# A change to a kernel

A Trainium2 kernel in Tile. Each change is traced through the code before it is run; then its result is given, and at the end why.

## The inputs

From the reference program:

~~~python
D_MODEL = 1024
BATCH = 1
SEQ = 512
DEPTH = 1
CHUNK = 64
N_META = 16
HEAD_DIM = 64
D_RW = D_MODEL // 2
H_RW = D_RW // HEAD_DIM
D_FX = D_MODEL // 2
H_FX = D_FX // HEAD_DIM
LORA_W = 64
LORA_A = 64
LORA_G = 128
D_FF = 4 * D_MODEL
QBLK = 128
C_RW = 3 * D_RW + LORA_W + LORA_A + LORA_G
C_FX = 3 * D_FX + H_FX
C_GATE = 2 * D_MODEL
C_IN = C_RW + C_FX + C_GATE
NORM_EPS = 1e-6
GN_EPS = 64e-5
DECAY_OFFSET = 0.5
kernel_name = "rwkv7_fox_gated_hybrid_trunk"
_drawn_inputs = setup_inputs
def setup_inputs(seed: int = 0) -> dict:
    key = jax.random.key(seed)
    ks = jax.random.split(key, 26)
    nrm = lambda k, shape, s: jax.random.normal(k, shape, jnp.float32) * s
    L = DEPTH
    return {
        "x": nrm(ks[0], (BATCH, SEQ, D_MODEL), 1.0),
        "meta": nrm(ks[1], (N_META, D_MODEL), 1.0),
        "norm_mix": 1.0 + nrm(ks[2], (L, D_MODEL), 0.02),
        "w_in": nrm(ks[3], (L, D_MODEL, C_IN), D_MODEL ** -0.5),
        "b_gate": nrm(ks[4], (L, C_GATE), 0.1),
        "b_f": 1.0 + nrm(ks[5], (L, H_FX), 0.5),
        "tm_mu": jax.random.uniform(ks[6], (L, C_RW), jnp.float32),
        "w0": jax.random.uniform(ks[7], (L, D_RW), jnp.float32, -4.0, 1.0),
        "w_lora_up": nrm(ks[8], (L, LORA_W, D_RW), LORA_W ** -0.5),
        "a0": nrm(ks[9], (L, D_RW), 0.1),
        "a_lora_up": nrm(ks[10], (L, LORA_A, D_RW), LORA_A ** -0.5),
        "g_lora_up": nrm(ks[11], (L, LORA_G, D_RW), LORA_G ** -0.5),
        "k_k": 0.85 + nrm(ks[12], (L, D_RW), 0.05),
        "k_a": 1.0 + nrm(ks[13], (L, D_RW), 0.05),
        "r_k": nrm(ks[14], (L, H_RW, HEAD_DIM), 0.1),
        "lnx_g": 1.0 + nrm(ks[15], (L, D_RW), 0.02),
        "lnx_b": nrm(ks[16], (L, D_RW), 0.02),
        "q_gain": 1.0 + nrm(ks[17], (L, HEAD_DIM), 0.02),
        "k_gain": 1.0 + nrm(ks[18], (L, HEAD_DIM), 0.02),
        "w_out_rw": nrm(ks[19], (L, D_RW, D_MODEL), D_RW ** -0.5),
        "w_out_fx": nrm(ks[20], (L, D_FX, D_MODEL), D_FX ** -0.5),
        "w_o": nrm(ks[21], (L, D_MODEL, D_MODEL), D_MODEL ** -0.5),
        "norm_mlp": 1.0 + nrm(ks[22], (L, D_MODEL), 0.02),
        "w_up": nrm(ks[23], (L, D_MODEL, D_FF), D_MODEL ** -0.5),
        "w_down": nrm(ks[24], (L, D_FF, D_MODEL), D_FF ** -0.5),
    }
def setup_inputs(seed=0):
    import zlib
    import numpy as np
    out = dict(_drawn_inputs(seed))
    spreads = {}
    factors = {'norm_mix': 3.954,
     'b_gate': 3.612,
     'a0': 4.921,
     'k_k': 64.0,
     'k_a': 3.592,
     'lnx_g': 186.686,
     'lnx_b': 196.254,
     'q_gain': 38.164,
     'k_gain': 38.022,
     'norm_mlp': 12.945}
    for name, (base, spread) in spreads.items():
        noise = np.random.default_rng([zlib.crc32(name.encode()), seed]).standard_normal(out[name].shape)
        drawn = base * np.exp(spread * noise) if base else spread * noise
        out[name] = __import__('jax').numpy.asarray(drawn.astype(out[name].dtype))
    for name, factor in factors.items():
        out[name] = (out[name] * factor).astype(out[name].dtype)
    return out
~~~

## The kernel

This version passes the check below. Parts that the changes do not touch are left out, as marked.

~~~python
import bisect
import math
from contextlib import ExitStack, nullcontext
import concourse.bass as bass
import concourse.tile as tile
from concourse import mybir
from concourse._compat import with_exitstack
F32 = mybir.dt.float32
F32R = mybir.dt.float32r
BF16 = mybir.dt.bfloat16
I32 = mybir.dt.int32
AF = mybir.ActivationFunctionType
ALU = mybir.AluOpType
AX = mybir.AxisListType
PSUM = bass.MemoryType.PSUM
# ... lines 16 to 18 left out
S = 512
TP = 576
PADT = TP - T
NCH = 9
# ... lines 23 to 27 left out
SLOTS = ("L0", "L1", "bkT", "Bm")
# ... lines 29 to 47 left out
def bc(ap, dim, n):
    shape = list(ap.shape)
    shape.insert(dim, n)
    return ap.unsqueeze(dim).to_broadcast(shape)
class Clock:
# ... lines 53 to 67 left out
    def ready(self, *aps):
        return max([self.w.get(a.tensor.name, 0.0) for a in aps] + [0.0])
    def book(self, eng, at, cost):
        sp = self.spans.setdefault(eng, [])
        for j in range(max(bisect.bisect_left(sp, (at, at)) - 1, 0), len(sp)):
            if sp[j][0] - at >= cost or (self.urgent and sp[j][0] > at):
                break
            at = max(at, sp[j][1])
        bisect.insort(sp, (at, at + cost))
        return at
    def read(self):
        new = self.nc.cur_bb.bb.instructions[self.seen:]
        self.seen += len(new)
        for x in new:
            outs = [o.bass_ap for o in x.outs if hasattr(o, "bass_ap")]
            ins = [o.bass_ap for o in x.ins if hasattr(o, "bass_ap")]
            if not outs:
                continue
            for o in outs:
                t = o.tensor
                if hasattr(t, "cap_key") and t.name not in self.free:
                    ring, n = self.rings.setdefault(str(t.cap_key).rsplit("_", 2)[0], []), t.tag_meta.bufs
                    self.free[t.name] = self.last(ring[-n]) if len(ring) >= n else 0.0
                    ring.append(t.name)
            names = [a.tensor.name for a in ins]
            out = outs[0].tensor.name
            eng = "Pool" if out.startswith("wlo") else str(x.engine).split(".")[-1]
            def cols(a):
# ... lines 96 to 107 stand in the diff
                self.pe = end = max(self.pe, deps) + cost
            else:
                size = max([cols(a) for a in outs + (ins if "Reduce" in str(x.opcode) else [])])
                if eng in self.RATE and "DMA" not in str(x.opcode):
                    fixed, per = self.RATE[eng]
                    end = self.book(eng, max(deps, self.last(out)), fixed + per * size) + fixed + per * size
                else:
                    cost = 0.3 + size * 128 * 4 / 2.0e5
                    end = self.book("DMA", max(deps, self.last(out)), cost) + cost + 2.0
            for o in outs:
# ... lines 118 to 122 left out
class Turns:
# ... lines 124 to 130 left out
    def run(self):
        ck = self.clock
        while self.streams:
# ... lines 134 to 137 left out
            at = next((i for i, t in enumerate(times) if t + self.ROOM[self.streams[i][0]] <= ck.pe + ck.SLACK), None)
            if at is None:
                at = min(range(len(times)), key=lambda i: times[i])
                assert times[at] < math.inf, "no stream can go on"
                ck.pe = max(ck.pe, times[at])
            s = self.streams[at]
            ck.urgent = 0 <= s[0] < 2
            with self.tc.high_priority() if ck.urgent else nullcontext():
# ... lines 146 to 149 left out
            ck.read()
@with_exitstack
def kernel_body(ctx, tc, ht, x, win, par, cst, gain, lora, wout, wo, wup, wdn, out, dbg=None):
    nc = tc.nc
    dbg = dbg or {}
    mm = nc.tensor.matmul
    act = nc.scalar.activation
    V, G, A = nc.vector, nc.gpsimd, nc.scalar
    def dump(name, ap):
        if name in dbg:
            nc.sync.dma_start(dbg[name], ap)
# ... lines 161 to 167 stand in the diff
    pr1 = cp.tile([128, 14], F32, name="pr1")
    prh = cp.tile([128, 4, 4], F32, name="prh")
    qg8 = cp.tile([128, 1], F32, name="qg8")
    eps = cp.tile([128, 1], F32, name="eps")
    even = cp.tile([128, 2], F32, name="even")
    smask = cp.tile([128, NCH, 64], BF16, name="smask")
    def rsqrt(x, pool, tag, shape, iters=3):
        y = pool.tile(shape, F32, name=tag + "y", tag=tag + "y")
# ... lines 176 to 187 left out
    def load_h(src, low, tag, bufs):
        raw = wp.tile([128, 512], F32, name=tag + "raw", bufs=bufs[0])
        asked.append(nc.sync.dma_start(raw, src))
        hi = wp.tile([128, 512], F32R, name=tag + "hi", bufs=bufs[1])
        lo = wp.tile([128, 512], F32R, name=tag + "lo", bufs=bufs[2])
        casts.append((A.copy(hi, raw), low.tensor_tensor(lo, raw, hi.bitcast(F32), ALU.subtract)))
        return hi, lo
    def load_w(src, low=(V, V)):
        return [load_h(src[:, 512 * j:512 * j + 512], low[j], "w", (4, 4, 4)) for j in range(2)]
# ... lines 197 to 214 left out
    def split(hi, lo, x):
        return A.copy(hi, x), V.tensor_tensor(lo, x, hi.bitcast(F32), ALU.subtract)
    def passes(w, x):
        return ((w[0], x[0]), (w[0], x[1]), (w[1], x[0]))
    yp = ctx.enter_context(tc.tile_pool(name="yp", bufs=1))
    kp = ctx.enter_context(tc.tile_pool(name="kp", bufs=1))
# ... lines 221 to 224 left out
    with ExitStack() as st:
# ... lines 226 to 228 left out
        def psm(name="psm"):
            return ps.tile([128, 512], F32, name=name, tag="sm", bufs=4)
# ... lines 231 to 233 left out
        rp = st.enter_context(tc.tile_pool(name="rp", bufs=1))
        def tshift(blk, dst, tag="tm"):
            tm = rp.tile([128, 1 + T], F32, name="tm", tag=tag)
            V.memset(tm[:, 0:1], 0.0)
            def evac(po, sl):
                act(tm[:, sl.start + 1:sl.stop + 1], po, AF.Copy, scale=pr[:, C_MU + blk:C_MU + blk + 1])
                return V.scalar_tensor_tensor(dst[:, sl], po, pr1[:, blk:blk + 1], tm[:, sl], ALU.mult, ALU.add)
            return evac
        V.memset(eps, 1e-6)
        tiny = rp.tile([128, 1], F32, name="tiny")
        primed, last = {}, {}
        ck = Clock(nc)
# ... lines 246 to 248 left out
        fF = kp.tile([8, T], F32, name="fF", tag="Bm", bufs=2)
# ... lines 250 to 252 left out
        lfs = [rp.tile([128, TP], F32, name=f"lf{i}", tag=("okk", "orr")[i]) for i in range(2)]
        lf, gf = (x[:, :T] for x in lfs)
        with tc.tile_pool(name="xp", bufs=2) as xp:
            ones = xp.tile([128, 128], F32, name="ones", bufs=1)
            V.memset(ones, 1.0)
            xt = [yp.tile([128, KB, HT], F32, name=f"xt{t}", tag=("y_rw", "y_fx")[t]) for t in range(2)]
# ... lines 259 to 270 left out
            nc.sync.dma_start(cs, cst)
# ... lines 272 to 282 left out
            rss = [xp.tile([128, HT], F32, name="rs", bufs=2) for t in range(2)]
# ... lines 284 to 307 left out
            def products(t, c):
                for q, po in enumerate(pos[t]):
                    for k in range(2 * c, 2 * c + 2):
                        i = 2 * q + k // 4
                        for n, (a, b) in enumerate(passes((ohi[i], olo[i]), U)):
                            mm(po, a[:, 128 * (k % 4):128 * (k % 4) + 128], b[:, k, tks[t]], start=k + n == 0, stop=k == 7 and n == 2)
            ET = mybir.EngineType
            with tc.manual_schedule(engines={ET.PE, ET.Activation, ET.DVE, ET.Pool}):
                V.memset(wf, 0.0)
                V.tensor_tensor(wf[:, :, :8], pr[:, C_FL:].rearrange("p (a b) -> p a b", b=8), bc(pr[:, C_GN:C_GN + 8], 2, 8), ALU.mult)
                V.tensor_scalar(pr1, pr[:, C_MU:C_MU + 14], -1.0, 1.0, ALU.mult, ALU.add)
                warm = psm("warm")
                for i in range(8):
                    mm(warm[:, :128], ones, ones, start=True, stop=True)
                col = [[psm(name)[:, :HT] for name in ("pss", "pf")] for t in range(2)]
                pos = [[ppj(tag)[:, :HT] for tag in tags] for tags in (("pj", "pj"), ("ch", "py"))]
                for c in range(4):
                    square(0, c)
                    for k in range(2):
                        mm(col[0][0], ones, sqs[0, c][:, k, :], start=c + k == 0, stop=c + k == 4)
# ... lines 328 to 351 left out
                A.copy(part[0], col[1][0])
                products(0, 0)
                col[1][0] = psm("pss")[:, :HT]
                mm(col[1][0], ones, part[0], start=True, stop=True)
# ... lines 356 to 378 left out
                for c in range(4):
                    products(1, c)
                    if c < 2:
                        A.copy(part[1 + c], col[c][1])
# ... lines 383 to 389 left out
                V.tensor_reduce(pick, ident.rearrange("p (g a) -> p a g", g=4)[:, :8, :], AX.X, ALU.add)
                for t in range(2):
                    pf = psm("pf")[:8, :HT]
                    mm(pf, pick, part[1 + t], start=True, stop=True)
# ... lines 394 to 397 left out
        y_rw = yp.tile([128, 4, S], F32, name="y_rw")
# ... lines 399 to 402 left out
        V.tensor_scalar(prh[:, 3, :], pr[:, C_KA:C_KA + 4], -0.5, 1.0, ALU.mult, ALU.add)
        V.tensor_scalar(qg8, pr[:, C_QG:C_QG + 1], 0.125, None, ALU.mult)
        for qd in range(4):
            for odd in range(2):
                G.memset(even[32 * qd:32 * qd + 32, odd:odd + 1], float(qd % 2 == odd))
        G.memset(smask, 1.0)
        G.memset(smask[:, :, 0:1], 0.0)
        tanh(gf, gf, scale=0.5)
# ... lines 411 to 417 stand in the diff
        hss = [slice(0, 64), slice(64, 128)]
        def banks(n):
            return ck.ring("sm", n, 4)
        chains, lent = [0], []
        def block_bank():
            free = [(ck.ring("pj", 1, 2), 0, "pj")]
            if not chains[0]:
                free += [(ck.ring(tag, 1, 1), 1, tag) for tag in ("ch", "py")]
# ... lines 426 to 443 left out
        def convert(job, raws):
# ... lines 445 to 447 left out
            for raw in raws:
                hi = wp.tile([128, 512], F32R, name="whi", bufs=4)
                lo = wp.tile([128, 512], F32R, name="wlo", bufs=4)
                after(A.copy(hi, raw), last["ACT"])
# ... lines 452 to 454 left out
        def projections(total):
            fetched, done = None, 0
            while done < total:
# ... lines 458 to 462 left out
                while cur is not None:
# ... lines 464 to 469 left out
                    for a0, a1 in parts:
                        po = None
                        n = 0
                        for k in range(KB):
                            if k % 2 == 0 or a1 - a0 > 300:
                                yield lambda f=po is None: max(ck.ready(*w[k // 4]), block_bank()[0] if f else 0.0)
# ... lines 476 to 479 left out
                            for a, b in passes(wk(w, k), U):
                                mm(po, a, b[:, k, a0:a1], start=n == 0, stop=n == 23)
                                n += 1
                        evac(po, slice(a0, a1))
# ... lines 484 to 488 left out
        def gate_job(i):
            def begin():
                def evac(po, sl):
                    gt = fp.tile([128, S], F32, name="gt")
                    act(gt, po, AF.Identity, bias=pr[:, C_BG + i:C_BG + i + 1])
                    A.dma_start(gates_d[i], gt)
# ... lines 495 to 503 left out
        def divided():
            yield chained[1]
            for k in range(2):
                split(*two(0, k), y_rw[:, k, :])
# ... lines 508 to 511 left out
            for k in range(2, 4):
                split(*two(0, k), y_rw[:, k, :])
        forgot = Event()
        def forget():
# ... lines 516 to 518 left out
            after(act(f1, f1, AF.Exp, scale=-1.0), pin)
# ... lines 520 to 595 left out
        def attention():
            for p in range(4):
# ... lines 598 to 632 left out
                def turned(i, pes):
                    for e in range(2):
# ... lines 635 to 639 left out
                        pt = psm("ppt")
# ... lines 641 to 644 left out
                        pt = pt.rearrange("p (a b) -> p a b", b=128)
# ... lines 646 to 650 left out
                def mixed():
                    yield lambda: max(ck.ready(vt, vm, pTm, *pT), banks(1))
                    py = psm("py")
# ... lines 654 to 689 left out
        def load_lora(p, part, bufs):
            raw = lora_raws.pop((p, part))
            lw = [wp.tile([128, 128], F32R, name=f"lw{part}{i}", bufs=bufs) for i in range(2)]
            after(A.copy(lw[0], raw), last["ACT"])
# ... lines 694 to 697 left out
        class Pair:
            def __init__(self, p):
                self.p, self.b0 = p, B_PAIR + 6 * p + 3
            def col(self, base):
                return pr[:, base + self.p:base + self.p + 1]
            def ask_block(self, name, i, bufs=1, need=None):
                def begin():
                    t = rp.tile([128, TP], F32, name=name, bufs=bufs)
                    setattr(self, name, t)
                    return tshift(3 * self.p + i, pad(t))
                return ask(1, self.b0 + i, begin, need=need)
            def ask_keys(self, need=None):
                self.k_in = self.ask_block("okk", 0, need=need)
                self.r_in = self.ask_block("orr", 1, need=need)
            def ask_values(self, need=None):
                self.v_in = self.ask_block("ov", 2, 2, need=need)
            def decay(self):
                p = self.p
                lw = load_lora(p, 0, 1)
                self.sg = sg = rp.tile([128, TP], F32, name="sg")
                self.tha = rp.tile([128, TP], F32, name="tha")
                dst = [pad(sg), pad(self.tha)]
                for a0, a1 in ((0, HT), (HT, T)):
                    yield lambda: max(ck.ready(lhi, llo, *lw), banks(2))
                    pos = [psm("pup")[:, :HT] for i in range(2)]
                    for n, (wi, xi) in enumerate(((0, 0), (0, 1), (1, 0))):
                        for po, hs in zip(pos, hss):
                            mm(po, lw[wi][hs], (lhi, llo)[xi][hs, 0, a0:a1], start=n == 0, stop=n == 2)
                    for i in range(2):
                        tanh(dst[i][:, a0:a1], pos[i], bias=prh[:, i, p:p + 1], scale=0.5)
                V.tensor_scalar(dst[0], dst[0], 0.5, 0.5, ALU.mult, ALU.add)
                self.lc = lc = rp.tile([128, TP], F32, name="lc")
                V.tensor_tensor_scan(lc, smask.rearrange("p a b -> p (a b)"), sg, 0.0, ALU.mult, ALU.add)
                self.P = P = rp.tile([128, NCH, 64], F32, name="P")
                act(P.rearrange("p a b -> p (a b)"), lc, AF.Exp, scale=-CDEC)
                act(lc, lc, AF.Exp, scale=CDEC)
                self.pend = rp.tile([128, NCH], F32, name="pend", bufs=4)
                V.tensor_copy(self.pend, P[:, :, 63])
            def keys(self):
                p = self.p
                okr, thr, kp, pinv = self.okk[:, PADT:], self.tha[:, PADT:], self.sg, v9(self.lc)
                self.sq = sq = rp.tile([128, TP], F32, name="sq")
                s_ = act(sq[:, :T], okr, AF.Square, scale=self.col(C_KK))
                yield lambda: max(ck.ready(sq), banks(2))
                for hc in (slice(0, HT), slice(HT, T)):
                    pq = psm("pkk")[:, :HT]
                    mm(pq, ones_blk, sq[:, hc], start=True, stop=True)
# ... lines 745 to 747 left out
                act(sq[:, :T], sq[:, :T], AF.Exp, scale=-0.5)
# ... lines 749 to 752 left out
                self.BK = BK = rp.tile([128, NCH, 2, 64], F32, name="BK", tag="BK")
                self.KT = KT = rp.tile([128, NCH, 2, 64], F32, name="KT", tag="KT")
# ... lines 755 to 757 left out
                V.tensor_tensor(KT, BK, self.P[:, :, 63:64].unsqueeze(2).to_broadcast([128, NCH, 2, 64]), ALU.mult)
            def rows(self):
                kkn, r3, P = v9(self.okk), v9(self.orr), self.P
                self.L = l0, l1 = [kp.tile([128, NCH, 128], F32, name=f"L{e}", bufs=2) for e in range(2)]
                V.scalar_tensor_tensor(l0[:, :, 1:64], kkn[:, :, 1:64], -1.0, P[:, :, 0:63], ALU.mult, ALU.mult)
                V.tensor_scalar(l0[:, :, 0:1], kkn[:, :, 0:1], -1.0, None, ALU.mult)
                A.copy(l1[hss[1], :, :64], l0[hss[1], :, :64])
                V.tensor_tensor(l0[:, :, 64:128], r3, P, ALU.mult)
                A.copy(l1[hss[1], :, 64:], l0[hss[1], :, 64:])
                G.tensor_tensor(self.sq[:, :S], self.orr[:, 64:], self.sg[:, 64:], ALU.mult)
            def bonus(self):
                rkb = rp.tile([128, 128], F32, name="rkb", tag="yT")
                after(V.tensor_scalar(rkb, ones_blk, self.col(C_RK), None, ALU.mult), last["DVE"])
                yield lambda: max(ck.ready(rkb, self.sq), banks(1))
                bp = psm("pbn")
                mm(bp, rkb, self.sq[:, :S], start=True, stop=True)
                self.bv = bv = rp.tile([128, S], F32, name="bv", bufs=2)
                V.tensor_tensor(bv, bp, self.ov[:, 64:], ALU.mult)
                act(bv, bv, AF.Identity, bias=self.col(C_LB))
            def scores(self):
                BK, L, KT = self.BK, self.L, self.KT
                self.bkT = bkT = kp.tile([128, NCH, 128], F32, name="bkT", bufs=2)
                self.Bm = Bm = kp.tile([128, NCH, 128], F32, name="Bm", bufs=2)
                for c0 in range(0, NCH, 3):
                    yield lambda: max(ck.ready(BK, *L) if c0 == 0 else 0.0, banks(2))
                    sb, sk = [psm("psr").rearrange("p (a b) -> p a b", b=128) for e in range(2)]
                    for j in range(3):
                        for sp, row, turn in ((sb, 0, 1), (sk, 1, -1)):
                            for (e, hs), os in zip(enumerate(hss), hss[::turn]):
                                mm(sp[os, j, :], BK[hs, c0 + j, row, :], L[e][hs, c0 + j, :], start=True, stop=True)
                    V.tensor_tensor(Bm[:, c0:c0 + 3, :], sb[:, :3, :], bc(tmask, 1, 3), ALU.mult)
                    for e, os in enumerate(hss[::-1]):
                        V.tensor_tensor(L[e][os, c0:c0 + 3, :], sk[os, :3, :], bc(tmask[os], 1, 3), ALU.mult)
                    yield lambda: max(ck.ready(KT), banks(1))
                    pb = psm("pbt").rearrange("p (a b) -> p a b", b=128)
                    for c in range(c0, c0 + 3):
                        nc.tensor.transpose(pb[:, c - c0, :], KT[:, c, :, :].rearrange("p a b -> p (a b)"), ident)
                    A.copy(bkT[:, c0:c0 + 3, :64], pb[:, :3, :64])
                    for hs, os in zip(hss, hss[::-1]):
# ... lines 797 to 803 stand in the diff
            At, X = (AX_[i][:, :1024].rearrange("p (a b) -> p a b", b=32) for i in range(2))
# ... lines 805 to 811 stand in the diff
            def blocks16(i):
                two = AX_[i][:, :1056].rearrange("p (b x) -> p b x", b=2)[:, :, :512]
                return two.rearrange("p b (t i) -> p b t i", i=32)[:, :, :16, :16]
            At2, X2 = blocks16(0), blocks16(1)
            tmp = rp.tile([128, 256], F32, name="tmp", tag="yT")
            for s in range(15):
                m, w = 15 - s, s + 1
                t3 = tmp[:, :2 * m * w].rearrange("p (b t j) -> p b t j", b=2, j=w)
                V.tensor_tensor(t3, At2[:, :, s + 1:, s:s + 1].to_broadcast([128, 2, m, w]), bc(X2[:, :, s, :w], 2, m), ALU.mult)
                V.tensor_tensor(X2[:, :, s + 1:, :w], X2[:, :, s + 1:, :w], t3, ALU.add)
# ... lines 822 to 867 stand in the diff
            def ppy(name):
                return ps.tile([128, 512], F32, name=name, tag="py", bufs=1)
            def new_uv(c):
                uv = rp.tile([128, 2, 2, 2, 64], F32, name="uv", bufs=2)
                pv = ppy("pvt").rearrange("p (a b) -> p a b", b=128)
                for pr_ in range(2):
                    nc.tensor.transpose(pv[:64, pr_, :], prs[pr_].ov[:, 64 * c:64 * c + 64], ident)
                for e in range(2):
                    A.copy(uv[hss[1 - e], :, e, :, :], bc(pv[:64, :2, 64 * e:64 * e + 64], 1, 2))
                return uv
            yield lambda: math.inf if lent else max(ck.ready(Tt, prs[1].bkT), ck.ring("py", 1, 1))
            uv = new_uv(0)
            for e, hs in enumerate(hss):
                V.memset(uv[hs, 1, e, :, :], 0.0)
            for c in range(NCH):
                yield lambda: max(ck.ready(uv), ck.ring("ch", 1, 1) if c == 0 else 0.0)
                ch = ps.tile([128, 512], F32, name="pch", tag="ch", bufs=1)[:, :384].rearrange("p (a b c) -> p a b c", b=2, c=64)
                for pr_ in range(2):
                    for e, hs in enumerate(hss):
                        mm(ch[hs, 0, pr_, :], prs[pr_].L[e][:, c, :64], uv[:, 1, e, pr_, :], start=True, stop=True)
                Rs = rp.tile([128, 2, 64], F32, name="Rs")
                V.tensor_copy(Rs, ch[:, 0])
# ... lines 890 to 896 stand in the diff
                    nxt = new_uv(c + 1)
                    if c == NCH - 2:
                        values_read[g].done = True
                        if g == 0:
                            seconds[0].ask_values()
                    SP = rp.tile([128, 2, 64], F32, name="SP")
                    for e, hs in enumerate(hss):
                        for pr_ in range(2):
                            act(SP[hs, pr_], uv[hs, 1, e, pr_], AF.Copy, scale=prs[pr_].pend[hs, c:c + 1])
                yield lambda: max(ck.ready(uv), ck.ring("py", 1, 1))
                if c < NCH - 1:
                    for pr_ in range(2):
                        for e, hs in enumerate(hss):
                            mm(ch[hs, 2, pr_, :], prs[pr_].bkT[:, c, 64 * e:64 * e + 64], uv[:, 0, e, pr_, :], start=True, stop=True)
                    for e, hs in enumerate(hss):
                        V.tensor_tensor(nxt[hs, 1, e], ch[hs, 2], SP[hs], ALU.add)
                if c > 0:
                    py = v9(ppy("pyy"))
                    for pr_ in range(2):
                        for e, hs in enumerate(hss):
                            mm(py[hs, pr_, :], prs[pr_].L[e][:, c, 64:128], uv[:, 1, e, pr_, :], start=pr_ == 0, stop=False)
                    for pr_ in range(2):
                        for e, hs in enumerate(hss):
                            mm(py[hs, pr_, :], prs[pr_].Bm[hs, c, 64:128], uv[hs, 0, e, pr_, :], start=False, stop=pr_ == 1)
                    A.copy(y[:, :, c - 1, :], py[:, :2, :])
                if c in (4, 8):
                    turns.add(4, group_norm(g, y[:, :, c - 4:c, :], c - 4, prs, lws))
                if c < NCH - 1:
                    uv = nxt
            chained[g].done = True
            chains[0] -= 1
        def group_norm(g, y, c0, prs, lws):
            st1 = rp.tile([128, 2, 4], F32, name="st1")
            V.tensor_reduce(st1, y, AX.X, ALU.add)
            V.tensor_scalar(st1, st1, 1.0 / 64, None, ALU.mult)
            V.tensor_tensor(y, y, bc(st1, 3, 64), ALU.subtract)
            ysq = rp.tile([128, 2, 4, 64], F32, name="ysq", tag="Ain")
            act(ysq, y, AF.Square)
            st2 = rp.tile([128, 2, 4], F32, name="st2")
# ... lines 936 to 948 stand in the diff
            for pr_ in range(2):
# ... lines 950 to 956 stand in the diff
            normalised[g][c0 // 4].done = True
        inverted = [Event() for g in range(2)]
        values_read = [Event() for g in range(2)]
        seconds = []
        chained = [Event() for g in range(2)]
        def recurrent():
            pairs = [Pair(p) for p in range(4)]
# ... lines 964 to 966 left out
            for g in range(2):
                prs = pairs[2 * g:2 * g + 2]
                for j, q in enumerate(prs):
# ... lines 970 to 972 left out
                    if j == 0:
                        prs[1].ask_keys(done)
                        prs[1].ask_values()
# ... lines 976 to 978 left out
                    q.rows()
# ... lines 980 to 983 left out
                    if j == 0:
                        yield from prs[1].decay()
# ... lines 986 to 991 left out
                yield from inverse(g, [q.Bm for q in prs], (lambda: pairs[2].ask_keys(inverted[0])) if g == 0 else lambda: None)
                inverted[g].done = True
                turns.add(0, chain(g, prs))
# ... lines 995 to 1007 left out
        dump("y_rw", y_rw.rearrange("p a b -> p (a b)"))
# ... lines 1009 to 1014 left out
    def ppd():
        tag = ("pj", "pj", "ch", "py")[wide[0] % 4]
        wide[0] += 1
        return ps.tile([128, 512], F32, name="pd", tag=tag, bufs=2 if tag == "pj" else 1)
    with ExitStack() as st:
# ... lines 1020 to 1024 left out
        for m in range(KB):
            w = ahead.pop() if ahead else load_w(wout[m])
            pp = []
            for br in range(2):
                g = mp.tile([128, S], F32, name=f"gl{br}", bufs=2)
                nc.sync.dma_start(g, gates_d[8 * br + m])
                act(g, g, AF.Tanh, scale=0.5)
                po = ppo()
                n = 0
                for k in range(4 * br, 4 * br + 4):
                    for a, b in passes(wk(w, k), (0, 1)):
                        mm(po, a, ys[k][:, b, :], start=n == 0, stop=n == 11)
# ... lines 1037 to 1040 left out
            merged = act(mhi[:, m, :], pp[0], AF.Copy, scale=0.5)
# ... lines 1042 to 1052 left out
        for j in range(2):
            we = yp.tile([128, 2, 2, 512], F32R, name=f"we{j}", tag=("y_rw", "y_fx")[j])
# ... lines 1055 to 1080 left out
        def turned(i, xt):
            tk = slice(128 * i, 128 * i + 128)
            for j in range(2):
                kk = slice(4 * j, 4 * j + 4)
                pt = ppd().rearrange("p (b c) -> p b c", c=128)
# ... lines 1086 to 1090 left out
        for i in range(4):
# ... lines 1092 to 1105 left out
            for j in range(2):
                cols = slice(512 * j, 512 * j + 512)
# ... lines 1108 to 1114 left out
    with ExitStack() as st:
# ... lines 1116 to 1141 left out
        B11, B12, B22, B21, T1, T2, T3, T4 = range(8)
# ... lines 1143 to 1145 left out
        ready = []
        sums = {}
# ... lines 1148 to 1181 left out
        for p0, n_pairs in zip(FIRST, SLICES):
# ... lines 1183 to 1191 left out
            for n, b_ in enumerate(blocks):
# ... lines 1193 to 1201 left out
                if n % 2 == 0:
                    R = yp.tile([128, 8, 256], F32, name="R", tag=("y_rw", "y_fx")[n // 2 % 2])
# ... lines 1204 to 1209 left out
            def product(x, left, start, stop, end=False):
                for j in range(n_pairs):
                    fill(1)
                    w = ready.pop(0)
# ... lines 1214 to 1222 left out
                    for i, k, u in order:
                        rows, cols = parts(x)[i]
                        for n, (a, c) in enumerate(passes((fhi, flo), u)):
                            mm(x[i][:, cols], a[:, k, left, 128 * rows:128 * rows + 128], c[:, cols], start=start and k == 0 and n == 0,
# ... lines 1227 to 1231 left out
            def gathered(v, left):
                for i, x in enumerate(own(left)):
                    if first:
                        A.copy(v[:, i], x)
                    else:
                        V.tensor_tensor(v[:, i], v[:, i], x, ALU.add)
            def add(a, b, i, x, op, cols=WHOLE):
                h = hr[a][b][:, i, cols]
                V.tensor_tensor(h, h, x[:, cols], op)
            def store(a, b, i, cols=WHOLE, queue=nc.sync):
                r0 = 256 * a + 128 * i
                queue.dma_start(out[r0:r0 + 128, 512 * b:512 * b + 512][:, cols], hr[a][b][:, i, cols])
            def added(a, b, left, op, end=False):
                xs = own(left, end)
                for n, (x, (i, cols)) in enumerate(zip(xs, parts(xs))):
                    add(a, b, i, x, op, cols)
                    if end:
                        store(a, b, i, cols, nc.scalar if n == 1 else nc.sync)
# ... lines 1250 to 1274 left out
def host_layout(x, meta, norm_mix, w_in, b_gate, b_f, tm_mu, w0, w_lora_up, a0, a_lora_up, g_lora_up, k_k, k_a, r_k,
                lnx_g, lnx_b, q_gain, k_gain, w_out_rw, w_out_fx, w_o, norm_mlp, w_up, w_down):
    import numpy as np
# ... lines 1278 to 1282 left out
    cols = [rw[:, 1536:]]
    for p in range(4):
        s = slice(128 * p, 128 * p + 128)
        cols += [fx[:, 512 * j:512 * j + 512][:, s] for j in (0, 1, 2)]
        cols += [rw[:, 512 * j:512 * j + 512][:, s] for j in (1, 0, 2)]
    win = blocks(np.concatenate(cols + [gt], axis=1))
# ... lines 1289 to 1296 left out
    par += [np.concatenate([q_gain[0]] * 2), np.concatenate([k_gain[0]] * 2)]
    par += list(b_gate[0].reshape(16, 128))
    bf = np.zeros(128, b_f.dtype)
    bf[:8] = b_f[0]
    par.append(bf)
    par += list(norm_mix[0].reshape(8, 128))
    par += list(fx[:, 1536:].reshape(8, 128, 8).transpose(0, 2, 1).reshape(64, 128))
    i = np.arange(128)
# ... lines 1305 to 1311 stand in the diff
        "ht": np.concatenate([meta, x[0]], axis=0).T.reshape(4, 2, 128, 2, HT).transpose(3, 0, 2, 1, 4).reshape(2, 4, 128, 2 * HT),
        "x": x[0],
        "win": win,
        "par": np.stack(par, axis=1),
        "cst": cst,
        "gain": norm_mlp,
        "lora": np.stack([np.concatenate([w_lora_up[0], a_lora_up[0]], axis=0), g_lora_up[0]], axis=1)
# ... lines 1319 to 1324 left out
def kernel(**inputs):
    import numpy as np
    import concourse.bacc as bacc
    from concourse.bass_utils import run_bass_kernel_spmd
    packed = host_layout(**{k: np.asarray(v) for k, v in inputs.items()})
    nc = bacc.Bacc("TRN2", target_bir_lowering=False, num_devices=1, dynamic_dma_scratch_size=1024)
    arrays, args = {}, []
    for name, a in packed.items():
        a = np.ascontiguousarray(a)
# ... lines 1334 to 1340 left out
~~~

## The check

Each version is built for the chip and then run in the instruction-level simulator with its race detector on. The run must end, and the outputs must be finite and agree with the reference within bounds. A version can fail by a data race, a semaphore race, a deadlock, NaN or inf, wrong values, a read of memory that it has not written, or a refusal by the build. The simulator fills memory that was never written with NaN and refuses most reads of bytes that still belong to an earlier tile. Tile gives a tile its slot at its first write; tiles of one tag take their slots in the order in which the code first writes them, while other ready work may be reordered; a deadlock over slots is found when the kernel is built. The race detector takes semaphore waits and drains, with what follows from them, as order. Queue order serves between TensorE's matmuls and transposes, except in the row-tile case below; on another engine it does not order a compute instruction's write after an earlier compute instruction's read, whatever the distance. It also counts as data races, when nothing orders them, two engines on one PSUM bank and 32-partition quadrant, reads included; two matmuls from different row tiles of one tiling mode into one bank and quadrant; and two Pool instructions in which different Q7 cores both read or both write the same 16 partitions, the cores being counted from each operand's start partition. A wait on an engine's compute instruction covers its earlier compute instructions. Most reads of SBUF or PSUM bytes last written under another tensor's name are refused, padding included.

## Change 1, to the kernel above

~~~diff
--- before.py
+++ after.py
@@ -96,12 +96,12 @@
                 return math.prod(n for _, n in a.ap[1:])
             deps = max([self.w.get(n, 0.0) for n in names] + [self.free.get(out, 0.0)])
             if eng == "PE":
-                n = max(cols(outs[0]), 64)
-                big = tuple(x.tile_size) == (128, 128)
+                n = cols(outs[0])
+                rows, width = x.tile_size
                 if ins[0].dtype == F32R:
                     cost = n / 2400 + 0.013
                 else:
-                    cost = n / 600 if big else n / 1200
+                    cost = n / 600 * max(rows * width / 16384, 1 / 4)
                 if self.form != tuple(x.tile_size):
                     self.form = tuple(x.tile_size)
                     cost += 0.1
@@ -161,7 +161,7 @@
     cp = ctx.enter_context(tc.tile_pool(name="cp", bufs=1))
     wp = ctx.enter_context(tc.tile_pool(name="wp", bufs=2))
     dr = ctx.enter_context(tc.tile_pool(name="dr", bufs=1, space=DRAM))
-    cs = cp.tile([128, 576], F32, name="cs")
+    cs = cp.tile([128, 544], F32, name="cs")
     pr = cp.tile([128, N_PAR], F32, name="pr")
     ident, ones_blk, tmask, cmask = (cs[:, 128 * i:128 * i + 128] for i in range(4))
     mask16 = cs[:, 512:]
@@ -411,7 +411,7 @@
         V.tensor_scalar(gf, gf, 0.5, 0.5, ALU.mult, ALU.add)
         split(lhi[:, B_GD, :], llo[:, B_GD, :], gf)
         fp = st.enter_context(tc.tile_pool(name="fp", bufs=1))
-        Tt = rp.tile([128, 2, NCH, 64], F32, name="Tt")
+        Tt = rp.tile([128, NCH, 2, 64], F32, name="Tt")
         G.memset(Tt, 0.0)
         ck.read()
         turns = Turns(tc, ck)
@@ -797,7 +797,6 @@
                         A.copy(bkT[hs, c0:c0 + 3, 64:], pb[os, :3, 64:])
         def inverse(g, Bms, late):
             n2 = 2 * NCH
-            low = [(slice(64 * e, 64 * e + 32), slice(64 * e + 32, 64 * e + 64)) for e in range(2)]
             Ain = rp.tile([128, 32, 32], F32, name="Ain", tag="Ain")
             G.memset(Ain[:, :, n2:], 0.0)
             AX_ = [rp.tile([128, 1152], F32, name=f"AX{i}", tag=("BK", "KT")[i]) for i in range(2)]
@@ -805,7 +804,7 @@
             G.memset(X, 0.0)
             G.memset(AX_[1][:, 0:1024:33], 1.0)
             for pr_ in range(2):
-                dst = Ain[:, :, NCH * pr_:NCH * pr_ + NCH].rearrange("p t n -> p n t")
+                dst = Ain[:, :, pr_:n2:2].rearrange("p t n -> p n t")
                 V.tensor_scalar(dst, Bms[pr_][:, :, :32], even[:, 0:1], None, ALU.mult)
                 V.scalar_tensor_tensor(dst, Bms[pr_][:, :, 32:64], even[:, 1:2], dst, ALU.mult, ALU.add)
             V.transpose(At, Ain)
@@ -822,46 +821,55 @@
             TT = rp.tile([128, 32, 32], F32, name="TT", tag="Ain")
             V.transpose(TT, X)
             V.transpose(At, X.rearrange("p t j -> p j t"))
-            Tt2 = Tt.rearrange("p a b c -> p (a b) c")
-            Dn, W2 = (AX_[i].rearrange("p (a b) -> p a b", b=64) for i in (1, 0))
-            for dst, src in ((Tt2, TT), (Dn, At)):
-                for odd in range(2):
-                    V.tensor_scalar(dst[:, :, 32 * odd:32 * odd + 32], src[:, :, :n2].rearrange("p t n -> p n t"), even[:, odd:odd + 1], None, ALU.mult)
-            def six(name, b0, lhs, rhs):
-                ps_ = psm(name)[:, :384].rearrange("p (a b) -> p a b", b=64)
-                for n in range(b0, b0 + 6):
-                    for hs in hss:
-                        mm(ps_[hs, n - b0, :], lhs(n)[hs], rhs(n)[hs], start=True, stop=True)
-                return ps_
-            for b0 in range(0, n2, 6):
-                yield lambda: max(ck.ready(Dn), banks(1))
-                p1 = six("pw", b0, lambda n: Bms[n // NCH][:, n % NCH, :64], lambda n: Dn[:, n, :])
-                V.tensor_tensor(W2[:, b0:b0 + 6, :], p1, bc(mask16, 1, 6), ALU.mult)
-            for b0 in range(0, n2, 6):
-                yield lambda: max(ck.ready(W2), banks(2))
-                p1 = six("pw", b0, lambda n: Tt2[:, n, :], lambda n: W2[:, n, :])
-                p2 = six("pw", b0, lambda n: W2[:, n, :], lambda n: Tt2[:, n, :])
-                V.tensor_tensor(Dn[:, b0:b0 + 6, :], Dn[:, b0:b0 + 6, :], p1, ALU.add)
-                V.tensor_tensor(Tt2[:, b0:b0 + 6, :], Tt2[:, b0:b0 + 6, :], p2, ALU.add)
-            W = rp.tile([128, n2, 32], F32, name="W", tag="orr")
+            Tc = Tt.rearrange("p c a b -> p (c a) b")
+            for odd in range(2):
+                to = slice(32 * odd, 32 * odd + 32)
+                V.tensor_scalar(Tc[:, :, to], TT[:, :, :n2].rearrange("p t n -> p n t"), even[:, odd:odd + 1], None, ALU.mult)
+            LIVE = NCH - 1
+            Dn, W2 = (AX_[i][:, :64 * LIVE].rearrange("p (a b) -> p a b", b=32) for i in (1, 0))
+            V.tensor_copy(Dn, At[:, :, 2:n2].rearrange("p t n -> p n t"))
+            qs = [slice(32 * q, 32 * q + 32) for q in range(4)]
+            cells = [(2 * c + pr_ - 2, pr_, c) for c in range(1, NCH) for pr_ in range(2)]
+            def half(q):
+                return qs[q % 2]
+            def bank(name):
+                return psm(name).rearrange("p (a b) -> p a b", b=32)
+            yield lambda: max(ck.ready(Dn), banks(1))
+            p1 = bank("pw")
+            for n, pr_, c in cells:
+                for q in range(4):
+                    mm(p1[qs[q], n, :], Bms[pr_][qs[q], c, half(q)], Dn[qs[q], n, :], start=True, stop=True)
+            V.tensor_tensor(W2, p1, bc(mask16, 1, 2 * LIVE), ALU.mult)
+            yield lambda: max(ck.ready(W2, Tt), banks(2))
+            p1, p2 = bank("pw"), bank("pw")
+            for n, pr_, c in cells:
+                for q in range(4):
+                    mm(p1[qs[q], n, :], Tt[qs[q], c, pr_, half(q)], W2[qs[q], n, :], start=True, stop=True)
+            for n, pr_, c in cells:
+                for q in range(4):
+                    mm(p2[qs[q], n, :], W2[qs[q], n, :], Tt[qs[q], c, pr_, half(q)], start=True, stop=True)
+            V.tensor_tensor(Dn, Dn, p1, ALU.add)
+            T2 = Tc[:, 2:, :]
+            for odd in range(2):
+                to = T2[:, :, 32 * odd:32 * odd + 32]
+                V.scalar_tensor_tensor(to, p2, even[:, odd:odd + 1], to, ALU.mult, ALU.add)
+            W = rp.tile([128, 2 * LIVE, 32], F32, name="W", tag="orr")
             chains[0] += 1
             late()
-            yield lambda: max(ck.ready(Dn, Tt2), banks(2))
-            pws = [psm("pw")[:, :NCH * 32].rearrange("p (a b) -> p a b", b=32) for pr_ in range(2)]
-            for pr_ in range(2):
-                for c in range(NCH):
-                    for r0, r1 in low:
-                        mm(pws[pr_][r1, c, :], Bms[pr_][r0, c, 32:64], Dn[r0, NCH * pr_ + c, :32], start=True, stop=True)
-                for r0, r1 in low:
-                    A.copy(W[r1, NCH * pr_:NCH * pr_ + NCH], pws[pr_][r1])
-            yield lambda: max(ck.ready(W), banks(2))
-            pws = [psm("pw2")[:, :NCH * 32].rearrange("p (a b) -> p a b", b=32) for pr_ in range(2)]
-            for pr_ in range(2):
-                for c in range(NCH):
-                    for r0, r1 in low:
-                        mm(pws[pr_][r0, c, :], W[r1, NCH * pr_ + c, :], Tt[r1, pr_, c, 32:64], start=True, stop=True)
-                for r0, r1 in low:
-                    A.copy(Tt[r0, pr_, :, 32:64], pws[pr_][r0])
+            yield lambda: max(ck.ready(Dn, Tt), banks(1))
+            p1 = bank("pw")
+            for n, pr_, c in cells:
+                for q in (0, 2):
+                    mm(p1[qs[q + 1], n, :], Bms[pr_][qs[q], c, 32:64], Dn[qs[q], n, :], start=True, stop=True)
+            for q in (1, 3):
+                A.copy(W[qs[q]], p1[qs[q]])
+            yield lambda: max(ck.ready(W), banks(1))
+            p1 = bank("pw2")
+            for n, pr_, c in cells:
+                for q in (0, 2):
+                    mm(p1[qs[q], n, :], W[qs[q + 1], n, :], Tt[qs[q + 1], c, pr_, 32:64], start=True, stop=True)
+            for q in (0, 2):
+                A.copy(T2[qs[q], :, 32:64], p1[qs[q]])
         def chain(g, prs):
             y = y_rw[:, 2 * g:2 * g + 2, :].rearrange("p a (b c) -> p a b c", c=64)
             lws = [load_lora(2 * g + pr_, 1, 2) for pr_ in range(2)]
@@ -890,7 +898,7 @@
                 yield lambda: ck.ready(Rs)
                 for pr_ in range(2):
                     for hs in hss:
-                        mm(ch[hs, 1, pr_, :], Tt[hs, pr_, c, :], Rs[hs, pr_], start=True, stop=True)
+                        mm(ch[hs, 1, pr_, :], Tt[hs, c, pr_, :], Rs[hs, pr_], start=True, stop=True)
                 for e, hs in enumerate(hss):
                     V.tensor_copy(uv[hs, 0, e], ch[hs, 1])
                 if c < NCH - 1:
@@ -936,13 +944,13 @@
             V.tensor_reduce(st2, ysq, AX.X, ALU.add)
             V.tensor_scalar(st2, st2, 1.0 / 64, 64e-5, ALU.mult, ALU.add)
             rs = rsqrt(st2, rp, "rsg", [128, 2, 4])
-            V.tensor_tensor(y, y, bc(rs, 3, 64), ALU.mult)
-            yield lambda: max(ck.ready(y_rw), banks(3))
-            pts = [psm("pyt").rearrange("p (a b) -> p a b", b=128) for pr_ in range(2)]
+            yn = ysq.rearrange("p a i d -> p (a i d)").rearrange("p (i a d) -> p i a d", i=4, a=2)
+            V.tensor_tensor(yn.rearrange("p i a d -> p a i d"), y, bc(rs, 3, 64), ALU.mult)
+            yield lambda: max(ck.ready(ysq), banks(2))
+            pt = psm("pyt").rearrange("p (a b) -> p a b", b=128)
             pos = psm("pg").rearrange("p (a b) -> p a b", b=256)
-            for pr_ in range(2):
-                for i in range(4):
-                    nc.tensor.transpose(pts[pr_][:64, i, :], y[:, pr_, i, :], ident)
+            for i in range(4):
+                nc.tensor.transpose(pt[:, i, :], yn[:, i].rearrange("p a d -> p (a d)"), ident)
             for pr_ in range(2):
                 for n, (a, b) in enumerate(passes(lws[pr_], [x[:, 1, NM + 64 * c0:NM + 64 * c0 + 256] for x in (lhi, llo)])):
                     mm(pos[:, pr_, :], a, b, start=n == 0, stop=n == 2)
@@ -950,7 +958,7 @@
                 p = 2 * g + pr_
                 yT = rp.tile([128, 4, 64], F32, name="yT", bufs=1)
                 for e, hs in enumerate(hss):
-                    A.copy(yT[hs], pts[pr_][:64, :, 64 * e:64 * e + 64])
+                    A.copy(yT[hs], pt[hss[pr_], :, hs])
                 yf = yT.rearrange("p a b -> p (a b)")
                 V.scalar_tensor_tensor(yf, yf, pr[:, C_LG + p:C_LG + p + 1], prs[pr_].bv[:, 64 * c0:64 * c0 + 256], ALU.mult, ALU.add)
                 V.tensor_tensor(y_rw[:, p, 64 * c0:64 * c0 + 256], yf, pos[:, pr_, :], ALU.mult)
@@ -1305,7 +1313,7 @@
     tm = np.concatenate([(i[:, None] % 64) < i[None, :64], (i[:, None] % 64) <= i[None, :64]], axis=1)
     cst = np.concatenate([np.eye(128), i[:, None] // 64 == i[None, :] // 64, tm,
                           np.where(i[None, :] > i[:, None], -1e30, 0.0),
-                          (i[:, None] // 16 % 4 == i[None, :64] // 16 + 1) & (i[:, None] // 16 % 2 == 1)], axis=1).astype(np.float32)
+                          (i[:, None] // 16 % 2 == 1) & (i[None, :32] < 16)], axis=1).astype(np.float32)
     wo_ = np.concatenate([w_out_rw[0], w_out_fx[0]], axis=0)
     wd = w_down[0].reshape(16, 2, 128, 2, 512).transpose(1, 3, 0, 2, 4).reshape(4, 2048, 512)[[0, 1, 3, 2]]
     return {
~~~

### Trace

1. The hunks, in order.
- `Clock.read`: the PE cost estimate now scales with `tile_size`. It affects the emission order.
- `cs` shrinks from 576 to 544 columns, so `mask16 = cs[:, 512:]` is 32 wide.
- `Tt` becomes `[128, NCH, 2, 64]`.
- `low` is removed.
- `Ain` column index becomes n = 2c + pr_.
- The body of `inverse` uses 32×32 matmuls per quadrant into "sm" banks, for chunks 1..8. It touches `Dn`, `W2` (in `AX_`), `W` (tag "orr") and `Tt`.
- `chain` reads `Tt[hs, c, pr_, :]`.
- `group_norm` writes the normalised values into `ysq` (tag "Ain") and uses one "sm" bank `pt` instead of two.
- The `yT` copy reads `pt[hss[pr_], :, hs]`.
- The host mask becomes 128×32.

2. Constant and index. `cst` has 128+128+128+128+32 = 544 columns, equal to `cs`. `pr_:18:2` gives 9 columns, 0,2..16 or 1,3..17, matching the 9 chunks of `Bms[pr_][:, :, :32]`. `Tc` merges `(c a)`, so its index is 2c + a, the same n. In `cells`, c=1, pr_=0 gives n=0; c=4, pr_=1 gives 7; c=8, pr_=1 gives 15. `At[:, :, 2:18]`, `T2 = Tc[:, 2:, :]` and the 16×32 = 512 fp32 bank all use n−2. The indices agree.

3. Written bytes and aliasing. `Dn` is `AX_[1][:, :512]`, over X. Both transposes read X before `V.tensor_copy(Dn, At…)`, and Tile tracks the write after read on that tile. `W2` is `AX_[0][:, :512]`, over `At`, and is written after the copy has read `At`. The copy's source and destination are different tiles, so no overlap hazard arises. All of `Tc` is written by the two `tensor_scalar` calls. `W` is written only in quadrants 1 and 3, and `W[qs[q + 1], n, :]` for q = 0, 2 reads exactly those. Nothing unwritten is read.

4. Values of the 32-block stage. For quadrant q, `Bms[pr_][qs[q], c, half(q)]` is the diagonal 32×32 block of a head: q=0 gives rows 0-31 and columns 0:32, q=1 gives rows 32-63 and columns 32:64. The old `Dn` was block-diagonal, so the diagonal blocks of the old product equal these products. The old mask kept row group 1 with column group 0, and row group 3 with column group 2. Inside a 32-block that is rows 16-31 and columns 0-15, which is `(i//16 % 2 == 1) & (j < 16)`. `p2` is added through `even[:, odd]`, which places it on the diagonal half of each quadrant. `W2`, `Dn` and `Tt` therefore match the old ones for chunks 1..8.

5. Chunk 0 is skipped. Does it need the corrections? `T` is left out, but with meta of 16 rows plus 512, T = 528 and PADT = 48, so the real rows of chunk 0 are 48..63, one 16-block. If pad keys are zero, `Bm` has no entry outside that block and the corrections vanish. The padding lines are left out. The off-diagonal half `Tt[r0, 0, pr_, 32:64]` is finite zero from the `even` multiply. No printed line makes this wrong.

6. PSUM banks in the first stage. The loop is `mm(p1[qs[q], n, :], Bms[pr_][qs[q], c, half(q)], Dn[qs[q], n, :])`. For n=0: q=0 is row tile 0 into quadrant 0, q=1 is row tile 32 into quadrant 1, q=2 is 64 into 2, q=3 is 96 into 3. The same holds at n=7 and n=15. Each quadrant of the bank receives writes from one row tile only. The Trainium skill, page "PSUM — Partial Sum Buffer", warns that two TensorE writes from different row tiles of one tiling mode into one bank × quadrant collide. The check counts that case per bank and quadrant, and here the quadrants differ. In the second stage `p1` and `p2` are two live tiles, each with the pattern q into q.

7. The off-diagonal stages. The third stage writes quadrant 1 from row tile 0 and quadrant 3 from row tile 64. The fourth writes quadrant 0 from row tile 32 and quadrant 2 from row tile 96. Within each tile the row tile per quadrant is again unique. Could a reused slot meet an earlier 32×32 write from another row tile? The "sm" tag has 4 slots, and other streams may take some between stages, so the fourth stage could land on a bank of stage one, where quadrant 0 came from row tile 0. The new tile's first write waits for that tile's release, which follows `V.tensor_tensor(W2, p1, …)`, itself waiting on those matmuls. That semaphore chain orders them. `A.copy(W[qs[q]], p1[qs[q]])` and the copies into `T2` are same-bank readers on another engine, which Tile serialises.

8. Operand legality. The new matmuls start at partitions 0, 32, 64 and 96. The Trainium skill, page "TensorE: Matmul & The Clock Gate", gives tile positions 0/32/64/96 taken from the operands' start partitions, and a measured 4×4 packing. `lhsT` and `rhs` start on the same quadrant in every call, including `W[qs[q+1]]` with `Tt[qs[q+1]]`; the old `low` loops also placed operands at 96. Every group has `start=True, stop=True`, so the clearing of written-bits loses no partial sum. Each VectorE call takes one PSUM tensor; the pointer scalar `even[:, odd:odd + 1]` is in SBUF, and all start at partition 0.

9. `group_norm`. `yn` views `ysq` as (i, a, d), and the output view `p a i d` matches `y` of shape [128,2,4,64]. The write follows `tensor_reduce(st2, ysq)`, since `rs` derives from it. `yn[:, i]` is 128 contiguous columns, and its transpose fills all 128 partitions of `pt[:, i, :]`, partition a·64 + d. `pt[hss[pr_], :, hs]` then equals the old `pts[pr_][:64, :, 64e:64e+64]`. The copy from partitions 64-127 to 0-63 is a 64-partition shift on ScalarE at a quadrant boundary, legal by dim 0. `y` is no longer scaled in place, but the last line overwrites those columns of `y_rw`.

10. Slot lifetime of "Ain". `ysq` now lives across the `yield`, until its transposes. Can that deadlock? For g=0, `group_norm` is added at c = 4 and c = 8, while `inverse(1)` allocates `Ain` and `TT` on the same one-slot tag. If `G.memset(Ain…)` is traced during the yield, it waits on Pool for transposes traced later. Those need `yn`, `ident` and an "sm" bank, and must precede on PE the matmuls that depend on `Ain`. `inverse` runs without a yield to its first `ck.ready(Dn)`, and its bank is taken at the first write, so it holds no "sm" slot while blocked. Tile reorders ready work, but first writes of "sm" keep trace order. A cycle needs inverse's "pw" traced before `pt` while `Ain` waits on `ysq`. That requires `inverse(1)` to start inside this one yield, and its modelled `Dn` time lies far behind `ck.ready(ysq)`. The ordering lines of `Turns` are partly left out, so this is possible, not shown. The two `ysq` tiles of one chain are four chunks apart.

11. Forecast. No fault is certain on the printed lines. The riskiest new access is four row tiles writing one bank, closed by `p1[qs[q], n, :]` keeping one row tile per quadrant. Behind it come a schedule-dependent slot cycle on "Ain" and the unseen padding of chunk 0. The version is expected to pass.

Verdict before the run: it passes the check (chance of passing: 66 in 100).

### Result

The version passed the check. It also gave the right result on a Trainium2 chip.

## Why change 1 passed

A near version failed with a data race:

~~~text
PsumBankConflict: PSUM bank conflict (core 0): PE WRITE(pw_1518) and the earlier PE WRITE(pw_1518) both use PSUM bank 2, partitions 64-95, and nothing orders them: the earlier instruction is PE instruction #738 and engine PE is only synchronized with PE instructions through #682. PSUM collision: two Tensor Engine matmuls from different row tiles (stationary operands at SBUF partitions 64 and 0, tiling mode 32x32) write the same PSUM bank quadrant (partitions 64-95 and 64-95) without ordering. The PE array runs different row tiles of one tiling mode concurrently; on trn2 this is NRT error 1004 (PSUM_COLLISION) at 4 or more fp32 columns per matmul and silently wrong sums at 1-2 columns.
[cut]
~~~

From that version to this one (the hunks that bear on the fault; 5 others are left out):

~~~diff
--- before.py
+++ after.py
@@ -832,6 +831,4 @@
             qs = [slice(32 * q, 32 * q + 32) for q in range(4)]
             cells = [(2 * c + pr_ - 2, pr_, c) for c in range(1, NCH) for pr_ in range(2)]
-            def home(q, pr_):
-                return qs[q ^ (2 * pr_)]
             def half(q):
                 return qs[q % 2]
@@ -842,5 +839,5 @@
             for n, pr_, c in cells:
                 for q in range(4):
-                    mm(p1[home(q, pr_), n, :], Bms[pr_][qs[q], c, half(q)], Dn[qs[q], n, :], start=True, stop=True)
+                    mm(p1[qs[q], n, :], Bms[pr_][qs[q], c, half(q)], Dn[qs[q], n, :], start=True, stop=True)
             V.tensor_tensor(W2, p1, bc(mask16, 1, 2 * LIVE), ALU.mult)
             yield lambda: max(ck.ready(W2, Tt), banks(2))
@@ -848,10 +845,10 @@
             for n, pr_, c in cells:
                 for q in range(4):
-                    mm(p1[qs[q], n, :], Tt[home(q, pr_), c, pr_, half(q)], W2[home(q, pr_), n, :], start=True, stop=True)
+                    mm(p1[qs[q], n, :], Tt[qs[q], c, pr_, half(q)], W2[qs[q], n, :], start=True, stop=True)
             for n, pr_, c in cells:
                 for q in range(4):
                     mm(p2[qs[q], n, :], W2[qs[q], n, :], Tt[qs[q], c, pr_, half(q)], start=True, stop=True)
             V.tensor_tensor(Dn, Dn, p1, ALU.add)
-            T2 = Tt.rearrange("p c a b -> p (c a) b")[:, 2:, :]
+            T2 = Tc[:, 2:, :]
             for odd in range(2):
                 to = T2[:, :, 32 * odd:32 * odd + 32]
@@ -864,5 +861,5 @@
             for n, pr_, c in cells:
                 for q in (0, 2):
-                    mm(p1[home(q + 1, pr_), n, :], Bms[pr_][qs[q], c, 32:64], Dn[qs[q], n, :], start=True, stop=True)
+                    mm(p1[qs[q + 1], n, :], Bms[pr_][qs[q], c, 32:64], Dn[qs[q], n, :], start=True, stop=True)
             for q in (1, 3):
                 A.copy(W[qs[q]], p1[qs[q]])
~~~

The place most likely to break is the 32×32 matmuls of `inverse`, where four row tiles write one "sm" bank. The rule, from the check and the message, is that two row tiles of one tiling mode may not write one bank and quadrant unordered; TensorE queue order does not serve.

`mm(p1[qs[q], n, :], Bms[pr_][qs[q], c, half(q)], …)` holds because the output quadrant depends on `q` alone, so each quadrant sees one row tile.

The near version wrote `p1[home(q, pr_), n, :]`, with `home` returning `qs[q ^ (2 * pr_)]`. At n=0 (`pr_`=0), q=2 writes partitions 64-95 from row tile 64. At n=1 (`pr_`=1), q=0 writes 64-95 from row tile 0. This matches the message (operands at 64 and 0, one tile `pw_1518`) and is likely its pair. `Tt[home(q, pr_), …]` and `p1[home(q + 1, pr_), n, :]` mix row tiles the same way; no run shows those failing.

The Trainium skill, page "PSUM — Partial Sum Buffer", quotes AWS as barring different row tiles from the same bank, which is wider than the message. Its measured case is bank × quadrant. The right result on the chip agrees with the narrower rule for this kernel.

The trace in hindsight. Step 6 decided it: one row tile per quadrant of `p1`, with step 7 extending this to the off-diagonal stages.

Step 6 cited only the bank × quadrant case and passed over the bank-wide AWS statement on the same page. The 4×4 packing cited in step 8 writes one bank per row tile, so it supports the tile positions, not the shared bank.

Step 5 rested on left-out padding lines and an inferred T = 528. Step 10 rested on left-out `Turns` lines and a guess about modelled times. The result settles both: values agree with chunk 0 skipped, and the build found no slot cycle on "Ain" for this schedule.

To carry over. When 32×32 matmuls are packed into one PSUM bank, list for each output quadrant the start partitions of the stationary operands over all loop trips, and check that only one appears unless a wait or an explicit drain orders them. An index that swaps quadrants by a loop variable, on the output or on the operand alone, breaks this.
